# A change to a kernel

A Trainium2 kernel in Tile. Each change is traced through the code before it is run; then its result is given, and at the end why.

## The inputs

From the reference program:

~~~python
D_MODEL = 1024
BATCH = 1
SEQ = 512
DEPTH = 2
GRID_W = 64
CTX_LEN = 256
HEAD_DIM = 64
ATTN_DIM = D_MODEL // 2
N_Q_HEADS = ATTN_DIM // HEAD_DIM
N_KV_HEADS = N_Q_HEADS // 4
Q_PER_KV = N_Q_HEADS // N_KV_HEADS
KV_DIM = N_KV_HEADS * HEAD_DIM
GMLP_DIM = D_MODEL - ATTN_DIM
GMLP_GROUP_DIM = 128
N_GMLP_GROUPS = GMLP_DIM // GMLP_GROUP_DIM
CHUNK = 128
MIX_DIM = ATTN_DIM + GMLP_DIM
IN_DIM = ATTN_DIM + 2 * KV_DIM + 2 * GMLP_DIM
FF_DIM = 4 * D_MODEL
Q_BLOCK = 128
ROPE_THETA = 10000.0
EPS = 1e-6
N_MOD = 6
kernel_name = "hybrid_gmlp_gqa_prefix_dit"
_drawn_inputs = setup_inputs
def setup_inputs(seed: int = 0) -> dict:
    key = jax.random.key(seed)
    ks = jax.random.split(key, 17)
    f32 = jnp.float32
    nrm = lambda k, shape, s: (jax.random.normal(k, shape, f32) * s)
    gain = lambda k, shape: 1.0 + 0.02 * jax.random.normal(k, shape, f32)
    return {
        "x": nrm(ks[0], (BATCH, SEQ, D_MODEL), 1.0),
        "c": nrm(ks[1], (BATCH, D_MODEL), 1.0),
        "ctx": nrm(ks[2], (BATCH, CTX_LEN, D_MODEL), 1.0),
        "c_ctx": nrm(ks[3], (D_MODEL,), 1.0),
        "w_mod": nrm(ks[4], (DEPTH, D_MODEL, N_MOD * D_MODEL), D_MODEL ** -0.5),
        "b_mod": nrm(ks[5], (DEPTH, N_MOD * D_MODEL), 0.02),
        "norm1_g": gain(ks[6], (DEPTH, D_MODEL)),
        "w_in": nrm(ks[7], (DEPTH, D_MODEL, IN_DIM), D_MODEL ** -0.5),
        "q_norm_g": gain(ks[8], (DEPTH, HEAD_DIM)),
        "k_norm_g": gain(ks[9], (DEPTH, HEAD_DIM)),
        "gmlp_norm_g": gain(ks[10], (DEPTH, GMLP_DIM)),
        "w_spatial": nrm(ks[11], (DEPTH, N_GMLP_GROUPS, CHUNK, CHUNK), CHUNK ** -0.5),
        "b_spatial": gain(ks[12], (DEPTH, N_GMLP_GROUPS, CHUNK)),
        "w_out": nrm(ks[13], (DEPTH, MIX_DIM, D_MODEL), MIX_DIM ** -0.5),
        "norm2_g": gain(ks[14], (DEPTH, D_MODEL)),
        "w_ff1": nrm(ks[15], (DEPTH, D_MODEL, FF_DIM), D_MODEL ** -0.5),
        "w_ff2": nrm(ks[16], (DEPTH, FF_DIM, D_MODEL), FF_DIM ** -0.5),
    }
def setup_inputs(seed=0):
    import zlib
    import numpy as np
    out = dict(_drawn_inputs(seed))
    spreads = {}
    factors = {'ctx': 3.367,
     'norm1_g': 4.145,
     'q_norm_g': 8.0,
     'k_norm_g': 8.0,
     'gmlp_norm_g': 7.095,
     'b_spatial': 7.271,
     'norm2_g': 2.863}
    for name, (base, spread) in spreads.items():
        noise = np.random.default_rng([zlib.crc32(name.encode()), seed]).standard_normal(out[name].shape)
        drawn = base * np.exp(spread * noise) if base else spread * noise
        out[name] = __import__('jax').numpy.asarray(drawn.astype(out[name].dtype))
    for name, factor in factors.items():
        out[name] = (out[name] * factor).astype(out[name].dtype)
    return out
~~~

## The kernel

This version passes the check below. Lines that stand in the diff are not repeated here, as marked.

~~~python
from contextlib import ExitStack
import numpy as np
import concourse.bass as bass
import concourse.tile as tile
from concourse import mybir
from concourse._compat import with_exitstack
F32 = mybir.dt.float32
F32R = mybir.dt.float32r
I32 = mybir.dt.int32
AF = mybir.ActivationFunctionType
ALU = mybir.AluOpType
AX = mybir.AxisListType
D = 1024
KT = 8
SEQ = 512
CTX = 256
T = SEQ + CTX
DEPTH = 2
HD = 64
EPS = 1e-6
GELU_A = 0.044715
# ... lines 22 to 31 stand in the diff
    tmp = ctx.enter_context(tc.tile_pool(name="tmp", bufs=1))
    psum = ctx.enter_context(tc.tile_pool(name="psum", bufs=1, space=bass.MemoryType.PSUM))
    seq = [0]
    def nm(s):
        seq[0] += 1
        return f"{s}_{seq[0]}"
    def unit(tag, shape, dt=F32R):
        return units.tile(shape, dt, tag=tag, name=nm(tag))
    def tw(shape, dt=F32):
        return tmp.tile(shape, dt, tag="w", name=nm("w"), bufs=3)
    def tsm(shape, dt=F32):
# ... lines 43 to 64 stand in the diff
        yi = small(n, I32)
        vec.tensor_scalar(yi, sh, -1.0, 1597463007.0, op0=ALU.mult, op1=ALU.add)
        y = yi.bitcast(F32)
        t = small(n)
        for _ in range(3):
            vec.tensor_tensor(out=t, in0=y, in1=y, op=ALU.mult)
            vec.scalar_tensor_tensor(out=t, in0=t, scalar=-0.5, in1=v, op0=ALU.mult, op1=ALU.mult)
            vec.scalar_tensor_tensor(out=y, in0=t, scalar=1.5, in1=y, op0=ALU.add, op1=ALU.mult)
        return y
    c1 = const.tile([128, 280], F32, name="c1")
    nc.sync.dma_start(c1, pk1)
    P1 = lambda k: c1[:, PK1[k][0]:PK1[k][1]]
# ... lines 77 to 89 stand in the diff
    S4 = const.tile([128, 8, 4], F32R, name="S4")
    for i in range(2):
        act.copy(S4[:, :, i], sc[:, i, :])
# ... lines 93 to 153 stand in the diff
                ts = slice((tp * 2 + t) * 128, (tp * 2 + t + 1) * 128)
# ... lines 155 to 183 stand in the diff
            vec.tensor_scalar_mul(g, g, s)
            for hf in range(2):
# ... lines 186 to 202 stand in the diff
        Q = [unit(f"B{3 + i}", [128, 2, T]) for i in range(4)]
        def qk(ps4, tp, nh, which):
            sq = tsm([128, 2, nh, 64])
# ... lines 206 to 213 stand in the diff
                vec.tensor_tensor(out=t1, in0=ps4, in1=bcast(G[:, which, 0, tp * 2:tp * 2 + 2, :]), op=ALU.mult)
                t2 = tsm([128, 2, nh, 64])
                for hf in range(2):
                    o, i = slice(hf * 32, hf * 32 + 32), slice(32 - hf * 32, 64 - hf * 32)
                    vec.tensor_tensor(out=t2[:, :, :, o], in0=ps4[:, :, :, i], in1=bcast(G[:, which, 1, tp * 2:tp * 2 + 2, o]), op=ALU.mult)
                vec.tensor_tensor(out=t1, in0=t1, in1=t2, op=ALU.add)
# ... lines 220 to 225 stand in the diff
            vec.tensor_tensor(out=stk[:, :, :, 64:128], in0=t1, in1=stk[:, :, :, 0:64].bitcast(F32), op=ALU.subtract)
# ... lines 227 to 266 stand in the diff
            if dst is None:
                dst = t
# ... lines 269 to 288 stand in the diff
                    vec.bn_stats(out=st[:, i, :], in_=v[:, i * 128:i * 128 + 128])
                    vec.bn_aggr(out=mv[:, i, :], in_=st[:, i, :])
                ve = small(4)
                vec.tensor_scalar(ve, mv[:, :, 1], 4 * EPS, None, op0=ALU.add)
                r = rsqrt(ve, 4)
                for i in range(4):
# ... lines 295 to 422 stand in the diff
    A = lambda a: np.asarray(a)
    C = np.ascontiguousarray
    f = np.float32
    L = DEPTH
    o = {}
    xt = np.concatenate([A(x)[0].T, A(ctx)[0].T], axis=1)
    o["xT"] = C(xt.reshape(4, 2, 128, T).transpose(0, 2, 1, 3))
    col = lambda v: A(v).reshape(-1, 128).T
    ng = np.stack([A(norm1_g), A(norm2_g)], 1)
    o["pk1"] = C(np.concatenate([col(A(c)[0]), col(c_ctx), col(b_mod), col(ng), col(gmlp_norm_g), np.eye(128, dtype=f)], axis=1))
    perm = np.arange(64).reshape(2, 2, 16).transpose(1, 0, 2).reshape(64)
    rows = lambda a: np.broadcast_to(a[:, None, :], (L, 128, a.shape[-1]))
    o["pk2"] = C(np.concatenate([rows(A(q_norm_g)[:, perm]), rows(A(k_norm_g)[:, perm]), rows(A(b_spatial).reshape(L, 512))], axis=2))
    r = np.repeat(np.arange(SEQ // 64, dtype=f), 64)
    cl = np.tile(np.arange(64, dtype=f), SEQ // 64)
    inv = (10000.0 ** (-np.arange(16, dtype=f) / 16)).astype(f)
    ang = np.stack([r[:, None] * inv, cl[:, None] * inv], axis=1).astype(f).reshape(4, 128, 32)
    o["rope"] = C(np.stack([np.cos(ang), np.sin(ang)]).astype(f).transpose(2, 0, 1, 3))
    o["wsT"] = C(A(w_spatial).transpose(0, 3, 1, 2).reshape(L, 128, 512))
    o["w_mod"] = C(A(w_mod).reshape(L, 4, 2, 128, 12, 512).transpose(0, 4, 1, 3, 2, 5).reshape(L, 12, 4, 128, 1024))
    w = A(w_in)
    wq = w[:, :, 0:512].reshape(L, D, 8, 64)[..., perm].reshape(L, D, 512)
    wk = w[:, :, 512:640].reshape(L, D, 2, 64)[..., perm].reshape(L, D, 128)
    wt = np.concatenate([wk, w[:, :, 640:768], wq, w[:, :, 1280:1792]], axis=2)
    o["w_tok"] = C(wt.reshape(L, 2, 4, 128, 5, 256).transpose(0, 4, 1, 3, 2, 5).reshape(L, 5, 2, 128, 1024))
    o["w_u"] = C(w[:, :, 768:1280].reshape(L, 8, 128, 4, 128).transpose(0, 3, 2, 1, 4).reshape(L, 4, 128, 1024))
    wo = A(w_out).reshape(L, 2, 4, 128, 4, 256).transpose(0, 1, 4, 3, 2, 5).reshape(L, 2, 4, 128, 1024)
    o["w_out"] = C(wo[:, ::-1])
    o["w_ff1"] = C(A(w_ff1).reshape(L, 8, 128, 32, 128).transpose(0, 3, 2, 1, 4).reshape(L, 32, 128, 1024))
    o["w_ff2"] = C(A(w_ff2).reshape(L, 8, 4, 128, 4, 256).transpose(0, 1, 4, 3, 2, 5).reshape(L, 8, 4, 128, 1024))
    return o
def kernel(**inputs):
    import concourse.bacc as _bacc
    from concourse.bass_utils import run_bass_kernel_spmd as _run
    nc = _bacc.Bacc("TRN2", target_bir_lowering=False, num_devices=1)
    lay = _layout(**inputs)
    arrays, args = {}, []
    for name in _ORDER:
        a = lay[name]
        arrays[f"in_{name}"] = a
        args.append(nc.dram_tensor(f"in_{name}", a.shape, mybir.dt.from_np(a.dtype), kind="ExternalInput").ap())
    out = nc.dram_tensor("out_T", (8, 128, SEQ), F32, kind="ExternalOutput").ap()
    with tile.TileContext(nc) as tc:
        trunk(tc, *args, out)
    r = _run(nc, [arrays], core_ids=[0])
    o = np.asarray(r.results[0]["out_T"]).reshape(D, SEQ)
    return np.ascontiguousarray(o.T)[None]
~~~

## The check

Each version is built for the chip and then run in the instruction-level simulator with its race detector on. The run must end, and the outputs must be finite and agree with the reference within bounds. A version can fail by a data race, a semaphore race, a deadlock, NaN or inf, wrong values, a read of memory that it has not written, or a refusal by the build. The simulator fills memory that was never written with NaN and refuses most reads of bytes that still belong to an earlier tile. Tile gives a tile its slot at its first write; tiles of one tag take their slots in the order in which the code first writes them, while other ready work may be reordered; a deadlock over slots is found when the kernel is built.

## Change 1, to the kernel above

~~~diff
--- before.py
+++ after.py
@@ -22,10 +22,75 @@
 GELU_S = GELU_A * float(np.sqrt(2.0 / np.pi))
 PK1 = {"c": (0, 8), "cc": (8, 16), "bmod": (16, 112), "ng": (112, 144), "gn": (144, 152), "ident": (152, 280)}
 PK2 = {"qg": (0, 64), "kg": (64, 128), "bs": (128, 640)}
+class Flow:
+    def __init__(self):
+        self.vt = 0.0
+        self.todo = []
+        self.n = 0
+        self.fillers = []
+        self.busy = False
+    def defer(self, delay, fn):
+        self.n += 1
+        self.todo.append((self.vt + delay, self.n, fn))
+        self.todo.sort(key=lambda e: e[:2])
+    def tick(self, ns=0.0):
+        self.vt += ns
+        if self.busy:
+            return
+        self.busy = True
+        while self.todo and self.todo[0][0] <= self.vt:
+            self.todo.pop(0)[2]()
+        self.busy = False
+    def fill(self, until):
+        while self.vt < until:
+            if not self.fillers:
+                nxt = min([until] + [e[0] for e in self.todo])
+                self.vt = max(self.vt, nxt)
+            else:
+                try:
+                    next(self.fillers[0])
+                except StopIteration:
+                    self.fillers.pop(0)
+            self.tick()
+    def drain(self):
+        while self.todo:
+            self.fill(self.todo[0][0] + 1e-6)
+    def run_fillers(self):
+        while self.fillers:
+            self.fill(self.vt + 1.0)
+def block_order():
+    o = [("mod", 0, j, kb) for j in (0, 2, 1, 3) for kb in range(4)]
+    mod = lambda l, j: [("mod", l, j, kb) for kb in range(4)]
+    tok = lambda l, g: [("tok", l, g, kb) for kb in range(2)]
+    for l in range(DEPTH):
+        o += tok(l, 0)
+        if l == 0:
+            o += mod(0, 4) + mod(0, 5)
+        o += tok(l, 1) + tok(l, 2)
+        o += [("u", l, m) for m in range(4)]
+        o += tok(l, 3) + tok(l, 4)
+        o += [("out", l, 0, nb) for nb in range(4)]
+        if l == 0:
+            for j in range(6, 12):
+                o += mod(0, j)
+        o += [("out", l, 1, nb) for nb in range(4)]
+        o += [("ff1", l, m) for m in range(4)]
+        nm = list(range(12))
+        for ch in range(8):
+            if ch < 7:
+                o.append(("ff1", l, ch * 4 + 4))
+            o += [("ff2", l, ch, nb) for nb in range(4)]
+            if ch < 7:
+                o += [("ff1", l, ch * 4 + 4 + i) for i in range(1, 4)]
+            if l + 1 < DEPTH and ch < 6:
+                for j in nm[ch * 2:ch * 2 + 2]:
+                    o += mod(l + 1, j)
+    return o
 @with_exitstack
 def trunk(ctx: ExitStack, tc: tile.TileContext, xT, pk1, pk2, rope, wsT, w_mod, w_tok, w_u, w_out, w_ff1, w_ff2, outT):
     nc = tc.nc
     vec, act, pe, pool_e = nc.vector, nc.scalar, nc.tensor, nc.gpsimd
+    fl = Flow()
     const = ctx.enter_context(tc.tile_pool(name="const", bufs=1))
     units = ctx.enter_context(tc.tile_pool(name="units", bufs=1))
     ring = ctx.enter_context(tc.tile_pool(name="ring", bufs=1))
@@ -43,22 +108,47 @@
         return tmp.tile(shape, dt, tag="s", name=nm("s"), bufs=3)
     def tk(shape, dt=F32R):
         return tmp.tile(shape, dt, tag="k", name=nm("k"), bufs=1)
-    def small(n, dt=F32, tag="m", bufs=16):
+    def small(n, dt=F32, tag="m", bufs=9):
         return tmp.tile([128, n], dt, tag=tag, name=nm(tag), bufs=bufs)
     def pa():
-        return psum.tile([128, 1024], F32, tag="a", name=nm("pa"), bufs=3)
+        return psum.tile([128, 1024], F32, tag="a", name=nm("pa"), bufs=2)
     def pb(shape=(128, 512)):
         return psum.tile(list(shape), F32, tag="b", name=nm("pb"), bufs=2)
+    def pt(shape=(128, 512)):
+        return psum.tile(list(shape), F32, tag="t", name=nm("pt"), bufs=2)
+    def mm(out, a, b, start, stop, n):
+        pe.matmul(out, a, b, start=start, stop=stop)
+        fl.vt += max(n / 2.4, 113.0) + 3.0
     def split(hi, lo, src):
         act.copy(hi, src)
         vec.tensor_tensor(out=lo, in0=src, in1=hi.bitcast(F32), op=ALU.subtract)
-    def wblock(src):
-        raw = ring.tile([128, 1024], F32, tag="raw", name=nm("raw"), bufs=3)
-        nc.sync.dma_start(raw, src)
-        hi = ring.tile([128, 1024], F32R, tag="hi", name=nm("hi"), bufs=4)
-        lo = ring.tile([128, 1024], F32R, tag="lo", name=nm("lo"), bufs=4)
-        split(hi, lo, raw)
+    order = block_order()
+    dram = {"mod": w_mod, "tok": w_tok, "u": w_u, "out": w_out, "ff1": w_ff1, "ff2": w_ff2}
+    state = {"pos": 0, "live": 0}
+    ready = []
+    RING = 4
+    def pump():
+        while state["live"] < RING and state["pos"] < len(order):
+            key = order[state["pos"]]
+            src = dram[key[0]]
+            for i in key[1:]:
+                src = src[i]
+            raw = ring.tile([128, 1024], F32, tag="raw", name=nm("raw"), bufs=3)
+            nc.sync.dma_start(raw, src)
+            hi = ring.tile([128, 1024], F32R, tag="hi", name=nm("hi"), bufs=RING)
+            lo = ring.tile([128, 1024], F32R, tag="lo", name=nm("lo"), bufs=RING)
+            split(hi, lo, raw)
+            ready.append((key, hi, lo))
+            state["pos"] += 1
+            state["live"] += 1
+    def take(*key):
+        pump()
+        k, hi, lo = ready.pop(0)
+        assert k == key, (k, key)
         return hi, lo
+    def release(n=1):
+        state["live"] -= n
+        pump()
     def rsqrt(v, n):
         sh = small(n, I32)
         vec.tensor_scalar(sh, v.bitcast(I32), 1, None, op0=ALU.logical_shift_right)
@@ -77,13 +167,11 @@
     ident = P1("ident")
     ones = const.tile([128, 128], F32, name="ones")
     pool_e.memset(ones, 1.0)
-    cs = const.tile([128, 2, 4, 32], F32, name="cs")
     X = [unit(f"X{i}", [128, 2, T], F32) for i in range(4)]
     for i in range(4):
         nc.scalar.dma_start(X[i], xT[i])
-    nc.scalar.dma_start(cs, rope)
     xk = lambda k: X[k // 2][:, k % 2, :]
-    sc = const.tile([128, 2, 8], F32, name="silu")
+    sc = tsm([128, 2, 8])
     act.activation(sc, c1[:, 0:16], AF.Tanh, scale=0.5)
     vec.scalar_tensor_tensor(out=sc, in0=sc, scalar=1.0, in1=c1[:, 0:16].rearrange("p (c k) -> p c k", c=2), op0=ALU.add, op1=ALU.mult)
     vec.tensor_scalar_mul(sc, sc, 0.5)
@@ -93,61 +181,87 @@
         vec.tensor_tensor(out=S4[:, :, 2 + i], in0=sc[:, i, :], in1=S4[:, :, i].bitcast(F32), op=ALU.subtract)
     modT = [const.tile([128, 48, 2], F32, name=f"modT{l}") for l in range(DEPTH)]
     Amod = [[const.tile([128, 8, 2], F32, name=f"A{l}{w}") for w in range(2)] for l in range(DEPTH)]
-    def mod_chunk(l, j):
+    def mod_chunk(l, j, lag=1200.0):
         ps = pb()
         n = 0
         for kb in range(4):
-            hi, lo = wblock(w_mod[l, j, kb])
+            hi, lo = take("mod", l, j, kb)
             for k2 in range(2):
                 for w in (hi, lo):
-                    pe.matmul(ps[0:4, :], S4[:, kb * 2 + k2, :], w[:, k2 * 512:(k2 + 1) * 512], start=n == 0, stop=n == 15)
+                    mm(ps[0:4, :], S4[:, kb * 2 + k2, :], w[:, k2 * 512:(k2 + 1) * 512], n == 0, n == 15, 512)
                     n += 1
+            release()
+            if kb < 3:
+                yield
         sm = tsm([4, 512])
         act.copy(sm, ps[0:4, :])
-        pt = pb((128, 4, 4))
-        for m in range(4):
-            pe.transpose(pt[:, m, :], sm[:, m * 128:(m + 1) * 128], ident[0:4, 0:4])
-        tb = small(8).rearrange("p (a b) -> p a b", b=2)
-        b0 = PK1["bmod"][0] + l * 48 + j * 4
-        vec.tensor_tensor(out=tb, in0=pt[:, :, 0:2], in1=c1[:, b0:b0 + 4].unsqueeze(2).broadcast_to([128, 4, 2]), op=ALU.add)
-        vec.tensor_tensor(out=modT[l][:, j * 4:j * 4 + 4, :], in0=pt[:, :, 2:4], in1=tb, op=ALU.add)
-        if j // 2 in (1, 4):
-            w, k0 = (0 if j // 2 == 1 else 1), (j % 2) * 4
-            g0 = PK1["ng"][0] + (l * 2 + w) * 8 + k0
-            vec.scalar_tensor_tensor(out=Amod[l][w][:, k0:k0 + 4, :], in0=modT[l][:, j * 4:j * 4 + 4, :], scalar=1.0,
-                                     in1=c1[:, g0:g0 + 4].unsqueeze(2).broadcast_to([128, 4, 2]), op0=ALU.add, op1=ALU.mult)
-    def norm_stats(off, n):
-        nt = n // 128
-        acc = tw([128, n])
-        for k in range(KT):
+        def fin():
+            p4 = pt((128, 4, 4))
+            for m in range(4):
+                pe.transpose(p4[:, m, :], sm[:, m * 128:(m + 1) * 128], ident[0:4, 0:4])
+            tb = small(8).rearrange("p (a b) -> p a b", b=2)
+            b0 = PK1["bmod"][0] + l * 48 + j * 4
+            vec.tensor_tensor(out=tb, in0=p4[:, :, 0:2], in1=c1[:, b0:b0 + 4].unsqueeze(2).broadcast_to([128, 4, 2]), op=ALU.add)
+            vec.tensor_tensor(out=modT[l][:, j * 4:j * 4 + 4, :], in0=p4[:, :, 2:4], in1=tb, op=ALU.add)
+            if j // 2 in (1, 4):
+                w, k0 = (0 if j // 2 == 1 else 1), (j % 2) * 4
+                g0 = PK1["ng"][0] + (l * 2 + w) * 8 + k0
+                vec.scalar_tensor_tensor(out=Amod[l][w][:, k0:k0 + 4, :], in0=modT[l][:, j * 4:j * 4 + 4, :], scalar=1.0,
+                                         in1=c1[:, g0:g0 + 4].unsqueeze(2).broadcast_to([128, 4, 2]), op0=ALU.add, op1=ALU.mult)
+        if lag:
+            fl.defer(lag, fin)
+        else:
+            fin()
+        yield
+    def run(gen):
+        for _ in gen:
+            fl.tick()
+    class Norm:
+        def __init__(self, l, w, off, n, cond):
+            self.l, self.w, self.off, self.n, self.cond = l, w, off, n, cond
+            self.acc = None
+        def step(self, k):
+            off, n = self.off, self.n
             if k == 0:
-                act.activation(acc, xk(0)[:, off:off + n], AF.Square)
-                continue
+                tg = "acc0" if off == 0 else "acc1"
+                self.acc = tmp.tile([128, n], F32, tag=tg, name=nm(tg), bufs=1)
+                act.activation(self.acc, xk(0)[:, off:off + n], AF.Square)
+                return
             sq = tsm([128, n])
             act.activation(sq, xk(k)[:, off:off + n], AF.Square)
-            vec.tensor_tensor(out=acc, in0=acc, in1=sq, op=ALU.add)
-        ps = pb()
-        for t in range(nt):
-            pe.matmul(ps[:, t:t + 1], acc[:, t * 128:(t + 1) * 128], ones[:, 0:1], start=True, stop=True)
-        v = small(nt)
-        vec.tensor_scalar(v, ps[:, 0:nt], 1.0 / D, EPS, op0=ALU.mult, op1=ALU.add)
-        r = rsqrt(v, nt)
-        dg = tw([128, nt, 128])
-        vec.tensor_tensor(out=dg, in0=ident.unsqueeze(1).broadcast_to([128, nt, 128]), in1=r.unsqueeze(2).broadcast_to([128, nt, 128]), op=ALU.mult)
-        bc = pb()
-        pe.matmul(bc[:, 0:n], ones, dg.rearrange("p a b -> p (a b)"), start=True, stop=True)
-        return bc
-    def norm_apply(l, w, h, off, n, cond, bc):
-        for k in range(KT):
-            t = tsm([128, n])
-            B = modT[l][:, w * 24 + k, cond:cond + 1]
-            vec.scalar_tensor_tensor(out=t, in0=xk(k)[:, off:off + n], scalar=Amod[l][w][:, k, cond:cond + 1], in1=bc[:, 0:n], op0=ALU.mult, op1=ALU.mult)
-            act.activation(h[k][:, 0, off:off + n], t, AF.Identity, bias=B)
-            vec.scalar_tensor_tensor(out=h[k][:, 1, off:off + n], in0=t, scalar=B, in1=h[k][:, 0, off:off + n].bitcast(F32), op0=ALU.add, op1=ALU.subtract)
-    def norm(l, w, h, off, n, cond):
-        norm_apply(l, w, h, off, n, cond, norm_stats(off, n))
+            vec.tensor_tensor(out=self.acc, in0=self.acc, in1=sq, op=ALU.add)
+        def sums(self):
+            n = self.n
+            nt = n // 128
+            ps = pt()
+            for t in range(nt):
+                pe.matmul(ps[:, t:t + 1], self.acc[:, t * 128:(t + 1) * 128], ones[:, 0:1], start=True, stop=True)
+            v = small(nt)
+            vec.tensor_scalar(v, ps[:, 0:nt], 1.0 / D, EPS, op0=ALU.mult, op1=ALU.add)
+            r = rsqrt(v, nt)
+            self.dg = tw([128, nt, 128])
+            vec.tensor_tensor(out=self.dg, in0=ident.unsqueeze(1).broadcast_to([128, nt, 128]), in1=r.unsqueeze(2).broadcast_to([128, nt, 128]), op=ALU.mult)
+        def bcast(self):
+            self.bc = pt()
+            pe.matmul(self.bc[:, 0:self.n], ones, self.dg.rearrange("p a b -> p (a b)"), start=True, stop=True)
+        def apply(self, h):
+            l, w, off, n, cond = self.l, self.w, self.off, self.n, self.cond
+            for k in range(KT):
+                t = tsm([128, n])
+                B = modT[l][:, w * 24 + k, cond:cond + 1]
+                vec.scalar_tensor_tensor(out=t, in0=xk(k)[:, off:off + n], scalar=Amod[l][w][:, k, cond:cond + 1], in1=self.bc[:, 0:n], op0=ALU.mult, op1=ALU.mult)
+                act.activation(h[k][:, 0, off:off + n], t, AF.Identity, bias=B)
+                vec.scalar_tensor_tensor(out=h[k][:, 1, off:off + n], in0=t, scalar=B, in1=h[k][:, 0, off:off + n].bitcast(F32), op0=ALU.add, op1=ALU.subtract)
+        def finish_later(self, d0, d1, h):
+            def one():
+                self.sums()
+                fl.defer(d1, two)
+            def two():
+                self.bcast()
+                self.apply(h)
+            fl.defer(d0, one)
     def proj_tok(l, grp, h, npair, sink):
-        wb = [wblock(w_tok[l, grp, kb]) for kb in range(2)]
+        wb = [take("tok", l, grp, kb) for kb in range(2)]
         for tp in range(npair):
             ps = pb((128, 2, 256))
             for t in range(2):
@@ -155,29 +269,41 @@
                 n = 0
                 for k in range(KT):
                     hi, lo = wb[k // 4]
-                    cs_ = slice((k % 4) * 256, (k % 4 + 1) * 256)
+                    c = slice((k % 4) * 256, (k % 4 + 1) * 256)
                     for a, b in ((h[k][:, 0, ts], hi), (h[k][:, 0, ts], lo), (h[k][:, 1, ts], hi)):
-                        pe.matmul(ps[:, t, :], a, b[:, cs_], start=n == 0, stop=n == 23)
+                        mm(ps[:, t, :], a, b[:, c], n == 0, n == 23, 256)
                         n += 1
+                    if k % 4 == 3:
+                        if tp == npair - 1 and t == 1:
+                            release()
+                        fl.tick()
             sink(tp, ps)
-    PARTS = {0: ((0, 512), (512, 256)), 1: ((0, 512),)}
-    def fm_mms(ps, pairs, part):
-        off, n = part
+            fl.tick()
+    DENSE = {0: ((0, 384), (384, 384)), 1: ((0, 512),)}
+    def fm_mms(dst, pairs, off, n):
         tot, i = 3 * len(pairs), 0
         for whi, wlo, rhi, rlo in pairs:
             for a, b in ((whi, rhi), (whi, rlo), (wlo, rhi)):
-                pe.matmul(ps[:, off:off + n], a, b[:, off:off + n], start=i == 0, stop=i == tot - 1)
+                mm(dst, a, b[:, off:off + n], i == 0, i == tot - 1, n)
                 i += 1
-    outdma = []
-    def layer(l):
+    def w8(wb, R):
+        whi, wlo = wb
+        return [(whi[:, k * 128:k * 128 + 128], wlo[:, k * 128:k * 128 + 128], R[k][:, 0, :], R[k][:, 1, :]) for k in range(KT)]
+    def w4(wb, m, R):
+        whi, wlo = wb
+        o = (m % 2) * 128
+        return [(whi[:, k * 256 + o:k * 256 + o + 128], wlo[:, k * 256 + o:k * 256 + o + 128], R[k][:, 0, :], R[k][:, 1, :]) for k in range(4)]
+    def layer(l, h, nxt):
         last = l == DEPTH - 1
         TQ = SEQ if last else T
         NP = TQ // 256
-        parts = PARTS[l]
-        ncond = 1 if last else 2
+        dense = DENSE[l]
+        nd, dn = len(dense), dense[0][1]
         k2 = const.tile([128, 640], F32, tag="k2", name=nm("k2"))
         nc.scalar.dma_start(k2, pk2[l])
         P2 = lambda k: k2[:, PK2[k][0]:PK2[k][1]]
+        cs = tsm([128, 2, 4, 32])
+        nc.scalar.dma_start(cs, rope)
         G = const.tile([128, 2, 2, 4, 64], F32, tag="G", name=nm("G"))
         for i, nme, s in ((0, "qg", HD ** -0.5), (1, "kg", 1.0)):
             g = P2(nme).rearrange("p (a b) -> p a b", a=2)
@@ -186,17 +312,6 @@
                 gb = lambda a: g[:, a, :].unsqueeze(1).broadcast_to([128, 4, 32])
                 vec.tensor_tensor(out=G[:, i, 0, :, hf * 32:hf * 32 + 32], in0=cs[:, 0], in1=gb(hf), op=ALU.mult)
                 vec.scalar_tensor_tensor(out=G[:, i, 1, :, hf * 32:hf * 32 + 32], in0=cs[:, 1], scalar=(-1.0, 1.0)[hf], in1=gb(1 - hf), op0=ALU.mult, op1=ALU.mult)
-        h = [unit(f"A{k}", [128, 2, T]) for k in range(8)]
-        norm(l, 0, h, 0, SEQ, 0)
-        norm(l, 0, h, SEQ, CTX, 1)
-        if l == 0:
-            mods = [4, 5, 6, 7, 8, 9, 10, 11]
-        else:
-            mods = []
-        def more_mod(n):
-            for _ in range(n):
-                if mods:
-                    mod_chunk(l, mods.pop(0))
         kA = unit("B0", [128, 2, T])
         kB = unit("B1", [128, 2, T])
         V = unit("B2", [128, 6, 2, 128])
@@ -206,8 +321,6 @@
             act.activation(sq, ps4, AF.Square)
             ss = small(2 * nh)
             vec.tensor_reduce(out=ss.rearrange("p (a b) -> p a b", b=nh), in_=sq, axis=AX.X, op=ALU.add)
-            vec.tensor_scalar(ss, ss, 1.0 / HD, EPS, op0=ALU.mult, op1=ALU.add)
-            r = rsqrt(ss, 2 * nh)
             t1 = tw([128, 2, nh, 64])
             if tp < 2:
                 bcast = lambda a: a.unsqueeze(2).broadcast_to([128, 2, nh, a.shape[-1]])
@@ -220,6 +333,8 @@
             else:
                 g = P2(("qg", "kg")[which]).unsqueeze(1).unsqueeze(1).broadcast_to([128, 2, nh, 64])
                 vec.tensor_tensor(out=t1, in0=ps4, in1=g, op=ALU.mult)
+            vec.tensor_scalar(ss, ss, 1.0 / HD, EPS, op0=ALU.mult, op1=ALU.add)
+            r = rsqrt(ss, 2 * nh)
             vec.tensor_tensor(out=t1, in0=t1, in1=r.rearrange("p (a b) -> p a b", b=nh).unsqueeze(3).broadcast_to([128, 2, nh, 64]), op=ALU.mult)
             stk = tk([128, 2, nh, 192 if which else 128])
             act.copy(stk[:, :, :, 0:64], t1)
@@ -227,40 +342,36 @@
             if which:
                 act.copy(stk[:, :, :, 128:192], t1)
             return stk
+        def turn(stk, tp, plan):
+            for dst, hs in plan:
+                p = pt()
+                for i, (hh, c0) in enumerate(hs):
+                    for t in range(2):
+                        o = i * 256 + t * 128
+                        pe.transpose(p[:, o:o + 128], stk[:, t, hh, c0:c0 + 128].bitcast(F32), ident)
+                act.copy(dst[:, :, tp * 256:tp * 256 + 256], p.rearrange("p (h t) -> p h t", h=2))
+            fl.vt += 110.0 * 4 * len(plan)
         def sink_kv(tp, ps):
             stk = qk(ps[:, :, 0:128].rearrange("p t (h d) -> p t h d", d=64), tp, 2, 1)
             vps = ps[:, :, 128:256].rearrange("p t (h d) -> p t h d", d=64)
             vd = V[:, tp * 2:tp * 2 + 2]
             act.copy(vd[:, :, :, 0:64], vps)
             vec.tensor_tensor(out=vd[:, :, :, 64:128], in0=vps, in1=vd[:, :, :, 0:64].bitcast(F32), op=ALU.subtract)
-            pt = pa()
-            for i in range(2):
-                for hh in range(2):
-                    for t in range(2):
-                        o = i * 512 + hh * 256 + t * 128
-                        pe.transpose(pt[:, o:o + 128], stk[:, t, hh, i * 64:i * 64 + 128].bitcast(F32), ident)
-            for i, dst in enumerate((kA, kB)):
-                act.copy(dst[:, :, tp * 256:tp * 256 + 256], pt[:, i * 512:i * 512 + 512].rearrange("p (h t) -> p h t", h=2))
+            fl.defer(LAG_QK, lambda: turn(stk, tp, [(kA, [(0, 0), (1, 0)]), (kB, [(0, 64), (1, 64)])]))
         def sink_q(grp):
             def f(tp, ps):
                 stk = qk(ps.rearrange("p t (h d) -> p t h d", d=64), tp, 4, 0)
-                pt = pa()
-                for hh in range(4):
-                    for t in range(2):
-                        o = hh * 256 + t * 128
-                        pe.transpose(pt[:, o:o + 128], stk[:, t, hh, :].bitcast(F32), ident)
-                for i in range(2):
-                    act.copy(Q[grp * 2 + i][:, :, tp * 256:tp * 256 + 256], pt[:, i * 512:i * 512 + 512].rearrange("p (h t) -> p h t", h=2))
+                fl.defer(LAG_QK, lambda: turn(stk, tp, [(Q[grp * 2 + i], [(2 * i, 0), (2 * i + 1, 0)]) for i in range(2)]))
             return f
         proj_tok(l, 0, h, 3, sink_kv)
-        more_mod(1)
+        if l == 0:
+            run(mod_chunk(0, 4))
+            run(mod_chunk(0, 5))
         proj_tok(l, 1, h, NP, sink_q(0))
-        more_mod(1)
         proj_tok(l, 2, h, NP, sink_q(1))
-        more_mod(2)
         U = [unit(f"C{i}", [128, 2, T], F32) for i in range(2)]
-        def gelu2(dst, src, n):
-            t = tsm([128, n])
+        def gelu2(dst, src, shape):
+            t = tsm(shape)
             act.activation(t, src, AF.Square)
             vec.scalar_tensor_tensor(out=t, in0=t, scalar=1.0 / GELU_A, in1=src, op0=ALU.add, op1=ALU.mult)
             act.activation(t, t, AF.Tanh, scale=GELU_S)
@@ -269,20 +380,21 @@
             vec.scalar_tensor_tensor(out=dst, in0=t, scalar=1.0, in1=src, op0=ALU.add, op1=ALU.mult)
             return dst
         for m in range(4):
-            whi, wlo = wblock(w_u[l, m])
+            wb = take("u", l, m)
             ps = pa()
-            for off, n in parts:
-                fm_mms(ps, [(whi[:, k * 128:k * 128 + 128], wlo[:, k * 128:k * 128 + 128], h[k][:, 0, :], h[k][:, 1, :]) for k in range(KT)], (off, n))
-                gelu2(U[m // 2][:, m % 2, off:off + n], ps[:, off:off + n], n)
-        more_mod(2)
-        wr = ring.tile([128, 1024], F32, tag="raw", name=nm("raw"), bufs=3)
-        nc.sync.dma_start(wr[:, 0:512], wsT[l])
+            for i, (off, n) in enumerate(dense):
+                fm_mms(ps[:, i * 512:i * 512 + n], w8(wb, h), off, n)
+                fl.tick()
+                gelu2(U[m // 2][:, m % 2, off:off + n], ps[:, i * 512:i * 512 + n], [128, n])
+            release()
+            fl.tick()
+        wr = ring.tile([128, 512], F32, tag="raw", name=nm("raw"), bufs=3)
+        nc.sync.dma_start(wr, wsT[l])
         ws = const.tile([128, 2, 512], F32R, tag="ws", name=nm("ws"))
-        split(ws[:, 0, :], ws[:, 1, :], wr[:, 0:512])
+        split(ws[:, 0, :], ws[:, 1, :], wr)
         def sink_g(gp):
             def f(tp, ps):
-                src = ps.rearrange("p t n -> p (t n)")
-                v = gelu2(None, src, 512)
+                v = gelu2(None, ps.rearrange("p t n -> p (t n)"), [128, 512])
                 st = small(24, tag="bn", bufs=2).rearrange("p (a b) -> p a b", b=6)
                 mv = small(8, tag="mv", bufs=2).rearrange("p (a b) -> p a b", b=2)
                 for i in range(4):
@@ -295,128 +407,232 @@
                     vec.tensor_scalar(v[:, i * 128:i * 128 + 128], v[:, i * 128:i * 128 + 128], mv[:, i, 0:1], r[:, i:i + 1], op0=ALU.subtract, op1=ALU.mult)
                 vg = tk([128, 2, 512])
                 split(vg[:, 0, :], vg[:, 1, :], v)
-                mx = pb((128, 2, 256))
-                for g in range(2):
-                    for t in range(2):
-                        c = slice(t * 256 + g * 128, t * 256 + g * 128 + 128)
-                        w = slice((gp * 2 + g) * 128, (gp * 2 + g) * 128 + 128)
-                        for i, (a, b) in enumerate(((0, 0), (0, 1), (1, 0))):
-                            pe.matmul(mx[:, g, t * 128:t * 128 + 128], vg[:, a, c], ws[:, b, w], start=i == 0, stop=i == 2)
-                e = tsm([128, 2, 256])
-                for g in range(2):
-                    G_ = gp * 2 + g
-                    g0 = PK1["gn"][0] + l * 4 + G_
-                    vec.scalar_tensor_tensor(out=e[:, g, :].rearrange("p (t q) -> p t q", t=2), in0=mx[:, g, :].rearrange("p (t q) -> p t q", t=2),
-                                             scalar=c1[:, g0:g0 + 1], in1=P2("bs")[:, G_ * 128:G_ * 128 + 128].unsqueeze(1).broadcast_to([128, 2, 128]),
-                                             op0=ALU.mult, op1=ALU.add)
-                u = U[gp][:, :, tp * 256:tp * 256 + 256]
-                vec.scalar_tensor_tensor(out=u, in0=e, scalar=0.5, in1=u, op0=ALU.mult, op1=ALU.mult)
+                def mixing():
+                    mx = pt((128, 2, 256))
+                    for g in range(2):
+                        for t in range(2):
+                            c = slice(t * 256 + g * 128, t * 256 + g * 128 + 128)
+                            w = slice((gp * 2 + g) * 128, (gp * 2 + g) * 128 + 128)
+                            for i, (a, b) in enumerate(((0, 0), (0, 1), (1, 0))):
+                                mm(mx[:, g, t * 128:t * 128 + 128], vg[:, a, c], ws[:, b, w], i == 0, i == 2, 128)
+                    e = tsm([128, 2, 256])
+                    for g in range(2):
+                        G_ = gp * 2 + g
+                        g0 = PK1["gn"][0] + l * 4 + G_
+                        vec.scalar_tensor_tensor(out=e[:, g, :].rearrange("p (t q) -> p t q", t=2), in0=mx[:, g, :].rearrange("p (t q) -> p t q", t=2),
+                                                 scalar=c1[:, g0:g0 + 1], in1=P2("bs")[:, G_ * 128:G_ * 128 + 128].unsqueeze(1).broadcast_to([128, 2, 128]),
+                                                 op0=ALU.mult, op1=ALU.add)
+                    u = U[gp][:, :, tp * 256:tp * 256 + 256]
+                    vec.scalar_tensor_tensor(out=u, in0=e, scalar=0.5, in1=u, op0=ALU.mult, op1=ALU.mult)
+                fl.defer(LAG_G, mixing)
             return f
         for gp in range(2):
             proj_tok(l, 3 + gp, h, NP, sink_g(gp))
-        more_mod(8)
         GM = []
-        for g in range(4):
-            gm = unit(f"A{g}", [128, 2, T])
-            split(gm[:, 0, 0:TQ], gm[:, 1, 0:TQ], U[g // 2][:, g % 2, 0:TQ])
-            GM.append(gm)
-        AT = Q
-        def attn_block(j, blk, pti):
+        def make_gm():
+            for g in range(4):
+                gm = unit(f"A{g}", [128, 2, T])
+                src = U[g // 2][:, g % 2, 0:TQ]
+                act.copy(gm[:, 0, 0:TQ], src)
+                pool_e.tensor_tensor(out=gm[:, 1, 0:TQ], in0=src, in1=gm[:, 0, 0:TQ].bitcast(F32), op=ALU.subtract)
+                GM.append(gm)
+        def gate(i, m, off, n, src):
+            for a, b, cond in ((0, SEQ, 0), (SEQ, T, 1)):
+                s, e = max(a, off), min(b, off + n)
+                if s < e:
+                    xs = xk(m)[:, s:e]
+                    vec.scalar_tensor_tensor(out=xs, in0=src[:, s - off:e - off], scalar=modT[l][:, i * 8 + m, cond:cond + 1], in1=xs, op0=ALU.mult, op1=ALU.add)
+        def proj4(keys, R, i, passes, bank, post=None):
+            wbs = {}
+            for pi, parts in enumerate(passes):
+                for m in range(8):
+                    if m // 2 not in wbs:
+                        wbs[m // 2] = take(*keys, m // 2)
+                    if bank == "a":
+                        p = pa()
+                    for q, (off, n) in enumerate(parts):
+                        if bank == "a":
+                            dst = p[:, q * 512:q * 512 + n]
+                        else:
+                            dst = pb()[:, 0:n]
+                        fm_mms(dst, w4(wbs[m // 2], m, R), off, n)
+                        gate(i, m, off, n, dst)
+                        if pi == len(passes) - 1 and q == len(parts) - 1 and m % 2:
+                            release()
+                        if post:
+                            post(m, off)
+                        yield
+        def attn_tile(j, blk, hh, qt, st):
             kvh = j // 2
             ctxq = blk == 2
             koff, nk = (SEQ, CTX) if ctxq else (0, T)
             nkt = nk // 128
-            mix = tmp.tile([128, 256], F32, tag="mix", name=nm("mix"), bufs=1)
-            for hh in range(2):
-                pth = unit(f"A{4 + 2 * (hh)}", [128, nkt, 256])
-                ptl = unit(f"A{5 + 2 * (hh)}", [128, nkt, 256])
-                for qt in range(2):
-                    qs = slice(blk * 256 + qt * 128, blk * 256 + qt * 128 + 128)
-                    ps = pa()
-                    for o in range(0, nk, 512):
-                        n = min(512, nk - o)
-                        for i, kk in enumerate((kA, kB)):
-                            pe.matmul(ps[:, o:o + n], Q[j][:, hh, qs], kk[:, kvh, koff + o:koff + o + n], start=i == 0, stop=i == 1)
-                    nmx = small(1)
-                    vec.tensor_reduce(out=nmx, in_=ps[:, 0:nk], axis=AX.X, op=ALU.max, negate=True)
-                    p = tw([128, nk])
-                    sm = small(1)
-                    act.activation(p, ps[:, 0:nk], AF.Exp, bias=nmx, accum_out=sm)
-                    rc = small(1)
-                    vec.reciprocal(rc, sm)
-                    vec.tensor_scalar_mul(p, p, rc)
-                    pt = pa()
-                    for kt in range(nkt):
-                        pe.transpose(pt[:, kt * 128:kt * 128 + 128], p[:, kt * 128:kt * 128 + 128], ident)
-                    pv_ = pt[:, 0:nk].rearrange("p (a b) -> p a b", b=128)
-                    d = slice(qt * 128, qt * 128 + 128)
-                    act.copy(pth[:, :, d], pv_)
-                    vec.tensor_tensor(out=ptl[:, :, d], in0=pv_, in1=pth[:, :, d].bitcast(F32), op=ALU.subtract)
+            if qt == 0:
+                if hh == 0:
+                    st["mix"] = tmp.tile([128, 256], F32, tag="mix", name=nm("mix"), bufs=1)
+                st[hh] = (unit(f"A{4 + 2 * hh}", [128, nkt, 256]), unit(f"A{5 + 2 * hh}", [128, nkt, 256]))
+            pth, ptl = st[hh]
+            mix = st["mix"]
+            qs = slice(blk * 256 + qt * 128, blk * 256 + qt * 128 + 128)
+            ps = pa()
+            for o in range(0, nk, 512):
+                n = min(512, nk - o)
+                for i, kk in enumerate((kA, kB)):
+                    mm(ps[:, o:o + n], Q[j][:, hh, qs], kk[:, kvh, koff + o:koff + o + n], i == 0, i == 1, n)
+            nmx = small(1)
+            vec.tensor_reduce(out=nmx, in_=ps[:, 0:nk], axis=AX.X, op=ALU.max, negate=True)
+            p = tw([128, nk])
+            sm = small(1)
+            act.activation(p, ps[:, 0:nk], AF.Exp, bias=nmx, accum_out=sm)
+            rc = small(1)
+            vec.reciprocal(rc, sm)
+            (pool_e if SCALE_POOL else vec).tensor_scalar_mul(p, p, rc)
+            def second():
+                d = slice(qt * 128, qt * 128 + 128)
+                step = min(3, nkt)
+                for k0 in range(0, nkt, step):
+                    tp_ = pt()
+                    for kt in range(k0, k0 + step):
+                        pe.transpose(tp_[:, (kt - k0) * 128:(kt - k0) * 128 + 128], p[:, kt * 128:kt * 128 + 128], ident)
+                    src = tp_[:, 0:step * 128].rearrange("p (a b) -> p a b", b=128)
+                    act.copy(pth[:, k0:k0 + step, d], src)
+                    vec.tensor_tensor(out=ptl[:, k0:k0 + step, d], in0=src, in1=pth[:, k0:k0 + step, d].bitcast(F32), op=ALU.subtract)
+                fl.vt += 110.0 * nkt
+                if qt == 1:
+                    fl.defer(LAG_PV, third)
+            def third():
                 o = pb()
                 n = 0
                 for kt in range(nkt):
-                    for pt_ in (pth, ptl):
-                        pe.matmul(o[:, 0:256], V[:, koff // 128 + kt, kvh, :], pt_[:, kt, :], start=n == 0, stop=n == 2 * nkt - 1)
+                    for s in (pth, ptl):
+                        mm(o[:, 0:256], V[:, koff // 128 + kt, kvh, :], s[:, kt, :], n == 0, n == 2 * nkt - 1, 256)
                         n += 1
                 t = tmp.tile([64, 256], F32, tag="pv", name=nm("pv"), bufs=1)
                 act.copy(t, o[64:128, 0:256])
                 vec.tensor_tensor(out=mix[hh * 64:hh * 64 + 64, :], in0=o[0:64, 0:256], in1=t, op=ALU.add)
-            b = slice(blk * 256, blk * 256 + 256)
-            split(AT[j][:, 0, b], AT[j][:, 1, b], mix)
-        for j in range(4):
-            for blk in range(NP):
-                attn_block(j, blk, 0)
-        def gate(i, m, off, n, ps):
-            cond = 0 if off == 0 else 1
-            xs = xk(m)[:, off:off + n]
-            vec.scalar_tensor_tensor(out=xs, in0=ps[:, off:off + n], scalar=modT[l][:, i * 8 + m, cond:cond + 1], in1=xs, op0=ALU.mult, op1=ALU.add)
-        def proj4(dram, R, i, orders, post=None):
-            wb = [wblock(dram[nb]) for nb in range(4)]
-            for ms, ps_parts in orders:
-                for m in ms:
-                    whi, wlo = wb[m // 2]
-                    ps = pa()
-                    for part in ps_parts:
-                        fm_mms(ps, [(whi[:, kk * 256 + (m % 2) * 128:kk * 256 + (m % 2) * 128 + 128], wlo[:, kk * 256 + (m % 2) * 128:kk * 256 + (m % 2) * 128 + 128],
-                                     R[kk][:, 0, :], R[kk][:, 1, :]) for kk in range(4)], part)
-                        gate(i, m, part[0], part[1], ps)
-                        if post:
-                            post(m, part)
-        proj4(w_out[l, 0], GM, 2, [(range(8), parts)])
-        proj4(w_out[l, 1], AT, 2, [(range(8), (p,)) for p in parts])
-        h2 = [unit(f"A{k}", [128, 2, T]) for k in range(8)]
-        norm(l, 1, h2, 0, SEQ, 0)
+                if hh == 1:
+                    b = slice(blk * 256, blk * 256 + 256)
+                    split(Q[j][:, 0, b], Q[j][:, 1, b], mix)
+            fl.defer(LAG_T if not ctxq else LAG_TC, second)
+        def attention(blks, period):
+            for j in range(4):
+                for blk in blks:
+                    st = {}
+                    for hh in range(2):
+                        for qt in range(2):
+                            t0 = fl.vt
+                            attn_tile(j, blk, hh, qt, st)
+                            fl.tick()
+                            fl.fill(t0 + period)
+        def gm_out():
+            fl.drain_local = True
+            make_gm()
+            yield from proj4(("out", l, 0), GM, 2, [[p] for p in ()] or [dense], "b")
+        def later_mods():
+            if l == 0:
+                for j in range(6, 12):
+                    yield from mod_chunk(0, j)
+        fl.drain()
+        fl.fillers = [gm_out(), later_mods()]
+        attention((0, 1), PERIOD[l])
+        n2 = [Norm(l, 1, *p) for p in (((0, 512, 0), (512, 256, 1)) if not last else ((0, 256, 0), (256, 256, 0)))]
         if not last:
-            norm(l, 1, h2, SEQ, CTX, 1)
-        nmods = list(range(12)) if not last else []
+            fl.run_fillers()
+            fl.fillers = [proj4(("out", l, 1), Q, 2, [[(0, 512)], [(512, 256)]], "b", lambda m, off: outpost(m, off))]
+        h2 = []
+        def outpost(m, off):
+            nr = n2[0 if off == 0 else 1]
+            nr.step(m)
+            if m == 7:
+                if not h2:
+                    h2.extend(unit(f"A{k}", [128, 2, T]) for k in range(8))
+                nr.finish_later(LAG_N0, LAG_N1, h2)
+        if not last:
+            attention((2,), PERIOD_C)
+        fl.drain() if last else None
+        fl.run_fillers()
+        if last:
+            run(proj4(("out", l, 1), Q, 2, [[(0, 256)], [(256, 256)]], "b", outpost))
         hslots = [f"B{i}" for i in range(7)] + ["C0"]
+        H = {}
+        def relu2(m, src, off, n):
+            hd = H[m]
+            r = tw([128] + list(src.shape[1:]))
+            act.activation(r, src, AF.Relu)
+            hi = hd[:, 0, off:off + n]
+            lo = hd[:, 1, off:off + n]
+            if len(src.shape) == 3:
+                hi, lo = (a.rearrange("p (a b) -> p a b", a=src.shape[1]) for a in (hi, lo))
+            act.activation(hi, r, AF.Square)
+            vec.tensor_tensor(out=r, in0=r, in1=r, op=ALU.mult)
+            vec.tensor_tensor(out=lo, in0=r, in1=hi.bitcast(F32), op=ALU.subtract)
+        def ff1_first():
+            wbs = [take("ff1", l, m) for m in range(4)]
+            for m in range(4):
+                H[m] = unit(hslots[m], [128, 2, T])
+            for pi, nr in enumerate(n2):
+                for m in range(4):
+                    ps = pb()
+                    fm_mms(ps[:, 0:nr.n], w8(wbs[m], h2), nr.off, nr.n)
+                    relu2(m, ps[:, 0:nr.n], nr.off, nr.n)
+                    if pi == 1:
+                        release()
+                    fl.tick()
+                fl.drain()
+        def ff1(m):
+            wb = take("ff1", l, m)
+            ps = pa()
+            H[m] = unit(hslots[m % 8], [128, 2, T])
+            for i, (off, n) in enumerate(dense):
+                fm_mms(ps[:, i * 512:i * 512 + n], w8(wb, h2), off, n)
+                if i == nd - 1:
+                    release()
+                fl.tick()
+            src = ps.rearrange("p (a b) -> p a b", a=2)[:, 0:nd, 0:dn] if nd > 1 else ps[:, 0:dn]
+            relu2(m, src, 0, TQ)
+        fl.drain_until_h = True
+        while not h2 or fl.todo:
+            fl.drain()
+        ff1_first()
         for ch in range(8):
-            H = []
-            for mm in range(4):
-                m = ch * 4 + mm
-                whi, wlo = wblock(w_ff1[l, m])
-                ps = pa()
-                for part in parts:
-                    fm_mms(ps, [(whi[:, k * 128:k * 128 + 128], wlo[:, k * 128:k * 128 + 128], h2[k][:, 0, :], h2[k][:, 1, :]) for k in range(KT)], part)
-                hd = unit(hslots[m % 8], [128, 2, T])
-                r = tw([128, TQ])
-                act.activation(r, ps[:, 0:TQ], AF.Relu)
-                act.activation(hd[:, 0, 0:TQ], r, AF.Square)
-                vec.tensor_tensor(out=r, in0=r, in1=r, op=ALU.mult)
-                vec.tensor_tensor(out=hd[:, 1, 0:TQ], in0=r, in1=hd[:, 0, 0:TQ].bitcast(F32), op=ALU.subtract)
-                H.append(hd)
-            end = ch == 7
-            def post(m, part):
-                if end and last:
-                    nc.sync.dma_start(outT[m], xk(m)[:, 0:SEQ])
-            proj4(w_ff2[l, ch], H, 5, [(range(8), (p,)) for p in parts] if end else [(range(8), parts)], post)
-            for _ in range(2):
-                if nmods and not end:
-                    mod_chunk(l + 1, nmods.pop(0))
+            if ch < 7:
+                ff1(ch * 4 + 4)
+            R = [H.pop(ch * 4 + kk) for kk in range(4)]
+            if ch < 7:
+                run(proj4(("ff2", l, ch), R, 5, [list(dense)], "a"))
+                for i in range(1, 4):
+                    ff1(ch * 4 + 4 + i)
+            elif last:
+                run(proj4(("ff2", l, ch), R, 5, [list(dense)], "a", lambda m, off: nc.sync.dma_start(outT[m], xk(m)[:, 0:SEQ])))
+            else:
+                n1 = [Norm(l + 1, 0, 0, 512, 0), Norm(l + 1, 0, 512, 256, 1)]
+                def post(m, off):
+                    nr = n1[0 if off == 0 else 1]
+                    nr.step(m)
+                    if m == 7:
+                        if not nxt:
+                            nxt.extend(unit(f"A{k}", [128, 2, T]) for k in range(8))
+                        nr.finish_later(LAG_N0, LAG_N1, nxt)
+                run(proj4(("ff2", l, ch), R, 5, [[(0, 512)], [(512, 256)]], "b", post))
+            if not last and ch < 6:
+                for j in range(ch * 2, ch * 2 + 2):
+                    run(mod_chunk(l + 1, j))
+    LAG_QK, LAG_G, LAG_T, LAG_TC, LAG_PV, LAG_N0, LAG_N1 = 5500.0, 5500.0, 4200.0, 3500.0, 2200.0, 1800.0, 2200.0
+    PERIOD, PERIOD_C, SCALE_POOL = (3500.0, 2700.0), 1500.0, True
+    first = [Norm(0, 0, 0, 512, 0), Norm(0, 0, 512, 256, 1)]
     for j in (0, 2, 1, 3):
-        mod_chunk(0, j)
-    for l in range(DEPTH):
-        layer(l)
+        run(mod_chunk(0, j, 0.0))
+    h0 = [unit(f"A{k}", [128, 2, T]) for k in range(8)]
+    for nr in first:
+        for k in range(KT):
+            nr.step(k)
+        nr.sums()
+        nr.bcast()
+        nr.apply(h0)
+    h1 = []
+    layer(0, h0, h1)
+    fl.drain()
+    layer(1, h1, None)
 _ORDER = ["xT", "pk1", "pk2", "rope", "wsT", "w_mod", "w_tok", "w_u", "w_out", "w_ff1", "w_ff2"]
 def _layout(x, c, ctx, c_ctx, w_mod, b_mod, norm1_g, w_in, q_norm_g, k_norm_g, gmlp_norm_g, w_spatial, b_spatial,
             w_out, norm2_g, w_ff1, w_ff2):
~~~

### Trace

1. Hunks in the diff's order.
   - `Flow` and `block_order` add a virtual clock `vt`, deferred calls, fillers and a fixed weight order.
   - Helpers: tag `m` 16→9 buffers, PSUM `a` 3→2, new PSUM tag `t` with 2, and `pump`/`take`/`release` over ring tags `raw`, `hi`, `lo`.
   - `cs` and `sc` move from const to tag `s`.
   - `mod_chunk` becomes a generator that defers `fin`.
   - `Norm` adds tags `acc0`, `acc1`, and splits stats, broadcast and apply.
   - `proj_tok`, `turn`, the sinks and `mixing` defer their transposes or mixing matmuls; `k` stays at 1 buffer.
   - Attention becomes `attn_tile`/`second`/`third`, with tags `A4`..`A7`, and fillers run between tiles.
   - `proj4`, `outpost`, `ff1_first` and `ff1` reuse `A0`..`A7` and `B0`..`B6`, `C0`.
   - The main sequence passes `h0`, `h1`.

2. PSUM: `a` is 2 × 4 KiB = 4 banks, `b` 2, `t` 2. That is 8 of 8, so it fits.

3. SBUF per partition, in bytes.
   - Units: 21 tags (X 4, A 8, B 7, C 2) × 6144 = 129024.
   - Ring: 3·4096 + 4·4096 + 4·4096 = 45056.
   - Const: c1 1120, ones 512, S4 128, modT 768, Amod 256, k2 2560, G 4096, ws 4096 = 13536.
   - Tmp: w 9216, s 6144, k 4096, m 288, bn 192, mv 64, acc0 2048, acc1 1024, mix 1024, pv 1024 = 25120.
   - The sum is 212736, against about 212,800 (about 208 KiB). It fits by some tens of bytes. The Trainium skill's SBUF page calls the limit approximate, so a little doubt stays.

4. Does `k` with one buffer survive the 5500 lag? One `tp` of `proj_tok` is 48 matmuls of N=256 at 113+3, so 5568. The inner `fl.tick()` at k=7, t=1 comes before the next `sink`, and 5568 ≥ 5500, so `turn` or `mixing` is emitted before the next `tk(...)`. This closes with a margin of 68.

5. Does `sm` in `mod_chunk` hold an `s` slot too long? The lag is 1200. The next chunk's two kb trips give 4·216.3·2 = 1730, and `proj_tok` reaches 12·116 = 1392 at its first tick. Fewer than three new `s` tiles come between.

6. Is the operand side legal? `pool_e.tensor_scalar_mul(p, p, rc)` and the `pool_e.tensor_tensor` in `make_gm` touch SBUF only. GpSimd reads no PSUM here.

7. Does `make_gm` read U too early? `fl.drain()` stands before `fl.fillers = [gm_out(), later_mods()]`, so every `mixing` has been emitted.

8. Layer 0 after `attention((0, 1), ...)`. Let the last tile start at T. Its QK matmuls cost 2·216.3+2·116 = 665, so `second` is due at T+4865 and its `third` at about T+7725. The fill stops at T+3500 or one step later, and `run_fillers` does nothing once the fillers are used up. It does not drain `todo`; `fl.drain() if last else None` skips layer 0.

9. Then `fl.fillers = [proj4(("out", l, 1), Q, ...)]` and `attention((2,), PERIOD_C)`. Tile 0 of block 2 adds 2·116 = 232, and fill runs to t0+1500. The first `next` emits 12 matmuls of 512, 2596 in all, that read `Q[kk][..., 0:512]`. If `third` of (j=3, blk=1) is still deferred, `Q[3]` columns 256:512 still hold queries. The likely timings of step 8 say it is.

10. Continue block 2. Each tile takes 232, then one granule of 2596 overshoots 1500. One tile may skip its granule when the late 1392 `third` fills it. So pass 0 (m=0..7) ends at tile 7 or 8 of 16, at clock F.
    Tiles 8..11 are j=2 and 12..15 are j=3. Pass 1 `(512, 256)` then starts at once. It reads `Q[2]` and `Q[3]` columns 512:768, whose `split(Q[j][:, 0, b], ...)` belongs to thirds emitted later. Those values are finite and wrong on every schedule.

11. At F, `outpost` with m=7 creates `h2` on A0..A7 and calls `finish_later(1800, 2200, h2)`. Pass 1 tiles cost 232+1392 plus 220 for a `second` and up to 464 for a `third`, about 1900. So `two` is emitted about 4000 to 7000 after F, near tiles 10 to 12, and it writes `h2[4]`, tag A4.

12. Tile 12 (j=3, hh=0) makes `unit("A4", [128, nkt, 256])`. Its first write is in `second`, at least 3732 after the tile starts, so at about F+9400 or later. The A4 order is therefore: `h2[4]` first, then the j=3 `pth`. `units` has `bufs=1`, so that `pth` waits until `h2[4]` is released.

13. When is `h2[4]` released? After its last reader, the matmuls of `ff1(31)` through `w8(wb, h2)`. Could the scheduler run those ahead of the blocked attention work? `ff1_first` takes `H[2] = unit("B2")`, and B2 holds `V`. `V` is read by `third` of j=3, which reads `pth`. Further, H[10] (also B2) needs H[2] gone. So `ff1(31)` needs V released, V needs `third` of j=3, `third` needs the A4 slot, and A4 needs `ff1(31)`. The cycle closes.

14. A second cycle agrees with it. Tiles 12 and 13 each hold one `t` slot, whose copy into `pth` is blocked. The ctx norm's `ps = pt()` comes later under the same tag, so the ctx half of `h2` is never written, and `ff1` on those columns cannot run. Reordering ready work cannot break this, because tiles of one tag are first written in code order.

15. Remaining places. Layer 1 drains before `run(proj4(("out", l, 1), ...))`, so its Q and A4 uses are ordered. The `take` order matches `block_order` for `out`, `mod`, `ff1` and `ff2`. `m` with 9 slots covers v, sh, yi and t, and no small tile crosses a deferral.

16. Weighing. The stale Q reads of steps 9 and 10 would give wrong values, but they need a run. The slot cycle of steps 12 to 14 lies in layer 0, follows from emission order alone, and is found when the kernel is built. The forecast is a deadlock over A4..A7 between `h2` and the context attention tiles. Wrong values are second, and the tight SBUF sum is a distant third.

Verdict before the run: it deadlocks (chance of passing: 4 in 100).

### Result

The version deadlocked.

~~~text
DeadlockException: Deadlock detected!
Tile A6_936_4457 (needed by I-4578, InstTensorCopy from kernel.py::498) is waiting for a slot of tag 'A6' of pool 'units' (bufs=1); all of that tag's slots are held by A6_907_4363.
Tile pt_992_4658 (needed by I-4659, InstMatmult from kernel.py::496) is waiting for a slot of tag 't' of pool 'psum' (bufs=2); all of that tag's slots are held by pt_968_4575, pt_981_4619.
Tile hi_1012_4735 (needed by I-4737, InstTensorCopy from kernel.py::123) is waiting for a slot of tag 'hi' of pool 'ring' (bufs=4); all of that tag's slots are held by hi_712_3630, hi_933_4450, hi_965_4568, hi_989_4651.
Tile raw_1060_5051 (needed by I-5052, InstDMACopy from kernel.py::137) is waiting for a slot of tag 'raw' of pool 'ring' (bufs=3); all of that tag's slots are held by raw_1011_4733, raw_1050_4979, raw_1055_5015.
Tile w_1007_4713 (needed by I-4715, InstActivation from kernel.py::486) is waiting for a slot of tag 'w' of pool 'tmp' (bufs=3); all of that tag's slots are held by w_974_4588, w_984_4629, w_997_4670.
If the tiles on a line above must be live at the same time, raise bufs= for their tag or give some of them another tag.
  line 681, in kernel: with tile.TileContext(nc) as tc:
~~~

## Trying a fix

Steps 11 to 14 found it: A6_907_4363 is most likely `h2[6]`, A6_936_4457 a later context `pth`, and pt_968_4575 with pt_981_4619 the blocked copies' sources. The repair must finish `h2` after context attention and mend the early `Q` reads of steps 9 and 10.

~~~diff
--- before.py
+++ after.py
@@ -539,10 +539,12 @@
         if not last:
             fl.run_fillers()
-            fl.fillers = [proj4(("out", l, 1), Q, 2, [[(0, 512)], [(512, 256)]], "b", lambda m, off: outpost(m, off))]
+            fl.drain()
+            rest = proj4(("out", l, 1), Q, 2, [[(0, 512)], [(512, 256)]], "b", lambda m, off: outpost(m, off))
+            fl.fillers = [(next(rest) for _ in range(8))]
         h2 = []
         def outpost(m, off):
             nr = n2[0 if off == 0 else 1]
             nr.step(m)
-            if m == 7:
+            if m == 7 and (last or off):
                 if not h2:
                     h2.extend(unit(f"A{k}", [128, 2, T]) for k in range(8))
@@ -550,6 +552,10 @@
         if not last:
             attention((2,), PERIOD_C)
-        fl.drain() if last else None
         fl.run_fillers()
+        fl.drain()
+        if not last:
+            h2.extend(unit(f"A{k}", [128, 2, T]) for k in range(8))
+            n2[0].finish_later(LAG_N0, LAG_N1, h2)
+            run(rest)
         if last:
             run(proj4(("out", l, 1), Q, 2, [[(0, 256)], [(256, 256)]], "b", outpost))
~~~

The eight early granules read only finished `Q` columns 0:512. Every context `third` precedes the first `h2` write and the pass over 512:768, so the A and `t` cycles disappear. The held projection keeps four weight blocks, but context attention takes none; at most three `w` tiles are live. A hidden fault elsewhere, the 68 ns margin of `k`, or the few spare SBUF bytes remain the risks. Chance of passing: 85 in 100.

The patched version passed the check.

The pass confirms that the emitted order is now feasible and the values are within bounds; the patched version was not run on a chip. It cures the fault. It gives up the overlap of context attention with the first `h2` finish and with the `(512, 256)` pass; the latent norm's squares, summed by `nr.step`, and the first eight granules still run there. The first `fl.drain()` also puts the last latent tiles ahead of context queries that need not wait. No hunk was run alone, so the `Q` repair is not separately proven.

## Why change 1 failed

The rule, from the message and the stated slot rule: tiles of a one-slot tag are first written in code order, so a long-lived tile must not come before a short-lived one whose result is needed to free it. Before the change, the code wrote all of `attn_block` and both `w_out` projections ahead of `h2` and its norm. That kept every short use of A4..A7 in front.

On a chip. The build stops while the instructions are being ordered, so no program exists and nothing reaches a chip.

The trace in hindsight. Step 12 looked for the blocked tile at j=3 under A4; the message reports it under A6, and it is likely the `pth` emitted just before that one, at j=2, hh=1.

Step 14, "Tiles 12 and 13 each hold one `t` slot": the holders are likely from tiles 10 and 11. The waiter that the message names comes from line 496, the transpose in `second`.

Step 8, "its `third` at about T+7725": if the fillers are used up at T+3500, the first granule runs from T+3732 to T+6328. So `second` is emitted at T+6328 and `third` is due at T+9188. Step 9's stale read of `Q[3]` then follows.

Step 3's doubt about space is settled for the build: the patched version keeps those tiles and passed. The same run shows that `k` with one buffer survives the 5500 lag. The stale Q reads of steps 9 and 10 never ran, because the build stopped first; the patched version emits the writes ahead of them.

To carry over. When deferred work or fillers are interleaved under a one-buffer tag, list the first writes of that tag in emission order. Check that no long-lived tile comes before a short-lived one whose result is needed to free it.
